# A change to a kernel

A Trainium2 kernel in raw Bass. Each change is traced through the code before it is run; then its result is given, and at the end why.

## The inputs

From the reference program:

~~~python
D_MODEL = 2048
BATCH = 1
SEQ = 256
DEPTH = 1
GRID_W = 64
D_ATTN = D_MODEL // 2
HEAD_DIM = 128
N_ATTN_HEADS = D_ATTN // HEAD_DIM
WIN_R = 8
WIN_C = 16
D_REC = D_MODEL - D_ATTN
REC_BLOCKS = 8
REC_BLOCK_W = D_REC // REC_BLOCKS
CONV_W = 4
C_RG = 8.0
D_IN_PROJ = 3 * D_ATTN + 2 * D_REC
D_FF = -(-8 * D_MODEL // (3 * 256)) * 256
D_PLE = 256
EPS = 1e-6
NEG_INF = -1e9
A_HEADS = D_MODEL // (2 * HEAD_DIM)
A_WIDTH = A_HEADS * HEAD_DIM
DILATED_PAIRS = ((128, 1), (512, 4), (2048, 16))
BLK = 128
ROPE_THETA = 500000.0
A_ROT_DIM = HEAD_DIM // 4
B_HEADS = D_MODEL // (2 * HEAD_DIM)
MLA_Q_RANK = D_MODEL // 4
MLA_KV_RANK = D_MODEL // 4
MLA_NOPE = 128
MLA_ROPE = 64
MLA_V = 128
B_WIDTH = B_HEADS * MLA_V
MIX_WIDTH = A_WIDTH + B_WIDTH
IN_SPLITS = [A_WIDTH, 2 * A_WIDTH, 3 * A_WIDTH, 3 * A_WIDTH + MLA_Q_RANK,
             3 * A_WIDTH + MLA_Q_RANK + MLA_KV_RANK]
IN_COLS = 3 * A_WIDTH + MLA_Q_RANK + MLA_KV_RANK + MLA_ROPE
PEER_HEADS = 8
PEER_N_KEYS = 128
def setup_inputs(seed=0):
    out = dict(first_inputs(seed))
    for name, value in second_inputs(seed + 1).items():
        if name != "x":
            out[name + "_2"] = value
    return out
def setup_inputs(seed=0):
    import zlib
    import numpy as np
    out = dict(_drawn_inputs(seed))
    spreads = {}
    factors = {'b_rg_a': 8.0, 'b_rg_i': 6.383, 'g_ple_pre': 3.607}
    for name, (base, spread) in spreads.items():
        noise = np.random.default_rng([zlib.crc32(name.encode()), seed]).standard_normal(out[name].shape)
        drawn = base * np.exp(spread * noise) if base else spread * noise
        out[name] = __import__('jax').numpy.asarray(drawn.astype(out[name].dtype))
    for name, factor in factors.items():
        out[name] = (out[name] * factor).astype(out[name].dtype)
    return out
~~~

## The kernel

This version passes the check below. Parts that the changes do not touch are left out, as marked.

~~~python
from contextlib import ExitStack, contextmanager
import numpy as np
import concourse.bass as bass
from concourse import mybir
ALU = mybir.AluOpType
ACT = mybir.ActivationFunctionType
AXX = mybir.AxisListType.X
F32 = mybir.dt.float32
F32R = mybir.dt.float32r
I32 = mybir.dt.int32
U32 = mybir.dt.uint32
P = 128
S = 256
T = S // P
# ... lines 15 to 91 left out
def build_program(nc, io):
    PLAN, N_CHUNKS = stream_plan()
    with ExitStack() as ctx:
# ... lines 95 to 101 left out
        def sem(name):
            if name not in sems:
                sems[name] = ctx.enter_context(nc.semaphore(name))
            return sems[name]
        ring = sb("ring", [P, SLOTS * CH])
        resid = sb("resid", [P, T, D])
        nat = sb("nat", [P, T, D])
# ... lines 109 to 113 left out
        ident = sb("ident", [P, P])
# ... lines 115 to 128 left out
        bank = [ctx.enter_context(nc.psum_tensor(f"bank{i}", [P, BAND], F32)) for i in range(8)]
# ... lines 130 to 241 left out
        for n in ("x_in", "cols_in", "consts_in", "bias_in", "rg_in", "bias_masked", "dve_step", "act_step",
                  "pool_step", "ones_set", "rms_in", "root_out", "hn_ready", "xr_padded",
# ... lines 244 to 247 left out
                  "rows_in", "h2_ready", "scores", "staged", "zeros_set", "hi_ready", "lo_ready",
# ... lines 249 to 254 left out
                  "mixed_piece", "mixed_sq", "h3_normed", "yg_gelu", "mod_u_in", "mod_u_out",
                  "down_half", "down_sq", "pgate_half", "wo_half", "x_turned", "x_hi_out",
# ... lines 257 to 326 left out
        def halves(ps):
# ... lines 328 to 347 left out
        def moving_chunk(n, out, lhs_hi, lhs_lo, first, last, halves=range(T), between=None, each=None):
            for k in range(4):
# ... lines 350 to 354 left out
                for t in halves:
# ... lines 356 to 358 left out
        def moving_high_first(pe, n, out, lhs_hi, lhs_lo, first, last, halves=range(T), each=None):
            for k in range(4):
                if each:
                    each(k)
                for t in halves:
# ... lines 364 to 368 left out
            for k in range(4):
                for t in halves:
# ... lines 371 to 377 left out
        class PacedPE:
# ... lines 379 to 388 left out
            def turn(self, h):
# ... lines 390 to 393 left out
                for kc in range(T):
                    for t in range(T):
                        m = pe.transpose(bank[6][:, kc * S + t * P:kc * S + (t + 1) * P],
                                         self.prob[:, h % 2, t, kc * P:(kc + 1) * P], ident[:, :])
# ... lines 398 to 492 left out
        def split_turn_hi(a, name, n, hi, scale):
            for k in range(n):
                a.wait_ge(sem("x_turned"), TURN_AT[name] + k + 1)
                a.activation(hi[:, k, :], bank[4 + k % 4][:, 0:S], ACT.Copy, scale=scale(k)).then_inc(
                    sem("x_hi_out"), 1)
        def mod_hi(a, steps, name, k, hi):
            ps = bank[4 + k % 4][:, 0:S]
            a.wait_ge(sem("x_turned"), TURN_AT[name] + k + 1)
# ... lines 501 to 625 left out
        def _(pe):
# ... lines 627 to 637 left out
            def x1_turn(k):
                for t in range(T):
                    m = pe.transpose(bank[4 + k % 4][:, t * P:(t + 1) * P], nat[:, t, k * P:(k + 1) * P], ident[:, :])
                m.then_inc(sem("x_turned"), 1)
# ... lines 642 to 655 left out
                    x1_turn(k + 4)
                m = paired_products(out_bank("xr", 0), ffn_hi[0][:, ks], raw_lo[0][:, ks], x1_hi[:, k, :],
                                    x1_pair(k), k == 0, k == KD - 1)
            m.then_inc(multiplied, 1)
            def gates(z, b):
                if z == 0 and b == 0:
                    pe.wait_ge(sem("rg_in"), 16)
                pe.wait_ge(sem("conv_done"), b + 1)
                n = z * RB + b
                if n >= 4:
                    pe.wait_ge(sem("gates_taken"), n - 3)
                for g in range(2):
                    m = pe.matmul(bank[4 + n % 4][:, g * S:(g + 1) * S], rg_w[:, z, g, b, :], xcT[:, b, :],
                                  start=True, stop=True)
                m.then_inc(sem("gates"), 1)
            def score1(pe, h, t, ps):
                return pe.matmul(ps, qkT[:, h, t * P:(t + 1) * P], qkT[:, NH + h, :], start=True, stop=True)
            at1 = PacedPE(pe, 0, score1, lambda kc, h: v1n[:, kc, h * HD:(h + 1) * HD], scratch1)
            for n in range(1, 24):
                if n == 1:
                    pe.wait_ge(sem("ple_copied"), 4)
                if n in (2, 3):
                    pe.wait_ge(sem("ple_copied_v"), n + 1)
                stationary_chunk(pe, ("xr", "q", "k")[n // 8], n % 8, x1_hi, x1_lo, pair=x1_pair)
                if 2 <= n < 10:
                    gates(0, n - 2)
                if n in (16, 20):
                    for b in range(4):
                        gates(1, n - 16 + b)
            for n in range(24, 32):
                c, q = (n - 24) // 4, n % 4
                wait_lo(pe, n)
                if q == 0:
                    wait_bank(pe, "v", 2 * c + 1)
                moving_chunk(n, lambda t: out_bank("v", 2 * c + t), of_half(x1_hi, 4 * q), of_half(x1_lo, 4 * q),
                             q == 0, q == 3).then_inc(multiplied, 1)
                if n == 30:
                    pe.wait_ge(sem("bias_masked"), 4)
                    pe.wait_ge(taken, out_no("v", 0))
                    pe.wait_ge(sem("gates_taken"), 2 * RB)
                    at1.scores(0)
            at1.scores(1)
            for h in range(NH):
                stationary_chunk(pe, "yg", h, x1_hi, x1_lo, between=(lambda: at1.values(h - 1)) if h else None)
                if h + 2 < NH:
                    at1.scores(h + 2)
                at1.turn(h)
            def wout_chunk(n, halves=range(T), between=None):
                i = n - N_IN
                part, c, q = i // 8, i // 2 % 4, i % 2
                if 0 in halves:
                    wait_lo(pe, n)
                    if q == 0 and i >= 6:
                        pe.wait_ge(taken, out_no("wout", 2 * (i // 2) - 4))
                hi, lo = ((heads1_hi, heads1_lo), (rec1_hi, rec1_lo))[part]
                return moving_chunk(n, lambda t: wout_bank(2 * (i // 2) + t), of_half(hi, 4 * q),
                                    of_half(lo, 4 * q), q == 0, q == 1, halves, between)
            def mean(part):
                pe.wait_ge(sem("heads_summed"), part + 1)
                for t in range(T):
                    m = pe.matmul(bank[5][:, 2 * part + t:2 * part + t + 1], conv_tmp[:, part, t * P:(t + 1) * P],
                                  ones[:, 0:1], start=True, stop=True)
                m.then_inc(sem("means"), 1)
            def ada_sum(g, acc=ada_acc):
                pe.wait_ge(sem("ada_sum"), g + 1)
                m = pe.matmul(ada_bank(g)[0:1, 0:ADA_W], ones[:, 0:1], acc, start=True, stop=True)
                m.then_inc(sem("ada_rowsum"), 1)
            pe.wait_ge(sem("at1_lo"), 4)
            pe.wait_ge(taken, out_no("wout", 0))
            wout_chunk(N_IN, between=lambda: at1.values(NH - 1)).then_inc(multiplied, 1)
            pe.wait_ge(sem("at1_lo"), NH)
            for n in range(N_IN + 1, N_IN + 13):
                if n == N_IN + 8:
                    pe.wait_ge(sem("rec_lo_out"), RB)
                wout_chunk(n).then_inc(multiplied, 1)
                if n in (N_IN + 2, N_IN + 5):
                    mean((n - N_IN) // 5)
            for n in range(N_IN + 13, N_IN + 16):
                m = wout_chunk(n, (0,))
                if n % 2:
# ... lines 736 to 753 stand in the diff
                    if high_first:
                        for k in range(KD):
                            nc.tensor.matmul(out_bank("gateup", j)[:, 0:2 * S], ffn_hi[j][:, k * P:(k + 1) * P], h3_pair(k),
                                             start=k == 0, stop=False)
                        wait_lo(pe, SPLIT_GU + j)
                        for k in range(KD):
                            m = nc.tensor.matmul(out_bank("gateup", j)[:, S:2 * S], raw_lo[j][:, k * P:(k + 1) * P],
                                                 h3_hi[:, k, :], start=False, stop=k == KD - 1)
                        m.then_inc(multiplied, 1)
                        continue
                    for k in range(KD):
                        ks = slice(k * P, (k + 1) * P)
                        if first and j == 0:
                            pe.wait_ge(sem("x_lo_out"), TURN_AT["h3"] + k + 1)
                            if k + 4 < KD:
                                h3_turn(k + 4)
                        m = paired_products(out_bank("gateup", j), ffn_hi[j % PARTS][:, ks], raw_lo[j % RAW][:, ks],
                                            h3_hi[:, k, :], h3_pair(k), k == 0, k == KD - 1)
                    m.then_inc(multiplied, 1)
            gateup_round(0, True)
            with loop(pe, KF // 4 - 1) as it:
                gateup_round(it + 1)
            pe.wait_ge(sem("mod_ready"), ADA_DOWN - 1)
            def down_chunk(m, halves=range(T)):
                half, q, c = m // (2 * HID_Q), m // 2 % HID_Q, 2 * (m // (2 * HID_Q)) + m % 2
                high_first = m == DOWN - 1 and 0 in halves
                if 0 in halves:
                    pe.wait_ge(sem("hi_ready" if high_first else "lo_ready"), SPLIT_DOWN + m + 1)
                    pe.wait_ge(sem("hid_ready"), half * HID_Q + q + 1)
                    if q == 0 and half:
                        pe.wait_ge(sem("mod_ready"), ADA_DOWN + 3)
                parts = hid_part(half * HID_Q + q)
                if high_first:
                    return moving_high_first(pe, SPLIT_DOWN + m, lambda t: down_bank(2 * c + t),
                                             lambda k, t: parts[:, 0, k, t * P:(t + 1) * P],
                                             lambda k, t: parts[:, 1, k, t * P:(t + 1) * P], False, True, halves)
                for k in range(4):
                    ks = slice(k * BAND, (k + 1) * BAND)
                    for t in halves:
                        ts = slice(t * P, (t + 1) * P)
                        i = split_products(down_bank(2 * c + t)[:, :], parts[:, 0, k, ts], parts[:, 1, k, ts],
                                           ffn_hi[m % PARTS][:, ks], raw_lo[m % RAW][:, ks],
                                           q == 0 and k == 0, q == HID_Q - 1 and k == 3)
                return i
            for m in range(DOWN - 3):
                down_chunk(m).then_inc(multiplied, 1)
                if m == 1:
                    pe.wait_ge(taken, out_no("down", 0))
                    ada_sum(ADA_DOWN - 1)
                for g in range(ADA_DOWN, ADA_FFN - 1):
                    if m == down_ada_ends(g) - 2:
                        if g >= ADA_DOWN + 3:
                            pe.wait_ge(taken, out_no("down", 4))
                        ada_sum(g)
            for m in range(DOWN - 3, DOWN):
                i = down_chunk(m, (0,))
                if m >= DOWN - 2:
                    i.then_inc(sem("down_half"), 1)
            for m in range(DOWN - 3, DOWN):
                i = down_chunk(m, (1,))
                i.then_inc(multiplied, 1)
                if m == DOWN - 3:
                    ada_sum(ADA_FFN - 1)
            pe.wait_ge(sem("mod_ready"), ADA_FFN)
            def n4_turn(k):
                pe.wait_ge(sem("resid_piece"), 8 + 4 + k // 4 + 1)
                for t in range(T):
                    m = pe.transpose(bank[4 + k % 4][:, t * P:(t + 1) * P], resid[:, t, k * P:(k + 1) * P], ident[:, :])
                m.then_inc(sem("x_turned"), 1)
            def n4_next(k):
                pe.wait_ge(sem("x_lo_out"), TURN_AT["n4"] + k + 1)
                if k + 4 < KD:
                    n4_turn(k + 4)
            def pgate_chunk(j, halves=range(T)):
                c, q = j // 4, j % 4
                if j == 4:
                    pe.wait_ge(sem("hi_ready"), SPLIT_PG + j + 1)
                    wait_bank(pe, "pgate", 2 * c + 1)
                    return moving_high_first(pe, SPLIT_PG + j, lambda t: out_bank("pgate", 2 * c + t),
                                             of_half(n4_hi, 4 * q), of_half(n4_lo, 4 * q), True, False)
                if 0 in halves:
                    wait_lo(pe, SPLIT_PG + j)
                    if q == 0:
                        wait_bank(pe, "pgate", 2 * c + 1)
                return moving_chunk(SPLIT_PG + j, lambda t: out_bank("pgate", 2 * c + t), of_half(n4_hi, 4 * q),
                                    of_half(n4_lo, 4 * q), q == 0, q == 3, halves,
                                    each=(lambda k: n4_next(4 * q + k)) if c == 0 else None)
            for k in range(4):
                n4_turn(k)
            for j in range(13):
                pgate_chunk(j).then_inc(multiplied, 1)
            ada_sum(ADA_FFN)
            for j in range(13, 16):
                m = pgate_chunk(j, (0,))
# ... lines 848 to 859 stand in the diff
                    x2_turn(k + 4)
            def x2_chunk(i, phase, j, each=None, between=None):
                c, q = j // 4, j % 4
                wait_lo(pe, SPLIT_P2 + i)
                if q == 0:
                    wait_bank(pe, phase, 2 * c + 1)
                moving_chunk(SPLIT_P2 + i, lambda t: out_bank(phase, 2 * c + t), of_half(x2_hi, 4 * q),
                             of_half(x2_lo, 4 * q), q == 0, q == 3, between=between, each=each).then_inc(multiplied, 1)
            def lat_turn(k):
                pe.wait_ge(sem("lat_ready"), 1 + k // KL)
                if k >= 4:
                    pe.wait_ge(sem("x_lo_out"), TURN_AT["n6"] + k - 3)
                for t in range(T):
                    m = pe.transpose(bank[4 + k % 4][:, t * P:(t + 1) * P], lat[:, t, k * P:(k + 1) * P], ident[:, :])
                m.then_inc(sem("x_turned"), 1)
            def head_turn(e):
                turned, tv, ta = turn_sems("tq")
                if e == 0:
                    pe.wait_ge(sem("x_lo_out"), TURN_AT["n6"] + 2 * KL)
                if e >= 4:
                    pe.wait_ge(ta if e % 2 else tv, (e - 4) // 2 + 1)
                pe.wait_ge(sem("rope_done"), 1 if e == 0 else 2 if e <= 8 else 3 if e <= 12 else 4)
                for t in range(T):
                    if e == 0:
                        m = pe.transpose(bank[4][0:64, t * P:(t + 1) * P], rot[:, t, 512:576], ident[:, :])
                    else:
                        m = pe.transpose(bank[4 + e % 4][:, t * P:(t + 1) * P], qk2[:, t, (e - 1) * P:e * P], ident[:, :])
                m.then_inc(turned, 1)
            def heads_turned(i):
                e0, e1 = TURN_CHUNK[i]
                return lambda k: head_turn(e0 + k) if e0 + k < e1 else None
            def rot_turn(b):
                turned = turn_sems("tr")[0]
                if b == 0:
                    pe.wait_ge(sem("rotq_ready"), 1)
                    pe.wait_ge(sem("at1_biased"), 2 * NH)
                if b == 2:
                    pe.wait_ge(sem("at1_pt_out"), 2 * NH)
                if b == 3:
                    pe.wait_ge(sem("at1_sq"), 2 * NH)
                    pe.wait_ge(sem("at1_lo"), 2 * NH)
                for h in (2 * b, 2 * b + 1):
                    for t in range(T):
                        m = pe.transpose(bank[4 + b][0:64, h % 2 * S + t * P:h % 2 * S + (t + 1) * P],
                                         rot[:, t, h * 64:(h + 1) * 64], ident[:, :])
                m.then_inc(turned, 1)
            def lat_pairs(i, o, k0, x_between=None):
                n = SPLIT_P2 + i
                wait_lo(pe, n)
                wait_bank(pe, "mla", o + 1)
                for s in range(4):
                    if s == 2 and x_between:
                        x_between()
                    for k in range(KL):
                        ks = slice((s * KL + k) * P, (s * KL + k + 1) * P)
                        m = split_products(out_bank("mla", o + s // 2)[:, s % 2 * S:(s % 2 + 1) * S],
                                           ffn_hi[n % PARTS][:, ks], raw_lo[n % RAW][:, ks], lat_hi[:, k0 + k, :],
                                           lat_lo[:, k0 + k, :], k == 0, k == KL - 1)
                m.then_inc(multiplied, 1)
            def lat_tokens(i, o, k0, between=None, each=None):
                wait_lo(pe, SPLIT_P2 + i)
                wait_bank(pe, "mla", o + 1)
                moving_chunk(SPLIT_P2 + i, lambda t: out_bank("mla", o + t), of_half(lat_hi, k0), of_half(lat_lo, k0),
                             True, True, between=between, each=each).then_inc(multiplied, 1)
            def score2(pe, h, t, ps):
                return pe.matmul(ps, natT[:, h, t * P:(t + 1) * P], natT[:, NH + h, :], start=True, stop=True)
            def score3(pe, h, t, ps):
                pe.matmul(ps, aux[:, 0, h * S + t * P:h * S + (t + 1) * P], aux[:, 1, h * S:(h + 1) * S],
                          start=True, stop=False)
                return pe.matmul(ps, rotT[0:64, h, t * P:(t + 1) * P], rotT[0:64, 8, :], start=False, stop=True)
            at2 = PacedPE(pe, NH, score2, lambda kc, h: v2a[:, kc, h * HD:(h + 1) * HD], scratch2)
            at3 = PacedPE(pe, 2 * NH, score3, lambda kc, h: v2n[:, kc, h * HD:(h + 1) * HD], scratch3)
            def paced_before(i):
                if OA_AT - 9 <= i < OA_AT - 1:
                    if i == 31:
                        pe.wait_ge(taken, out_no("v2", 2))
                    if i == 35:
                        pe.wait_ge(taken, out_no("mla", 0))
                    return lambda: at2.values(i - 31)
                if 43 <= i < 51:
                    return lambda: at3.values(i - 43)
                return None
            def paced_after(i):
                if i == 28:
                    pe.wait_ge(turn_sems("tq")[1], 9)
                    pe.wait_ge(turn_sems("tq")[2], 8)
                    at2.scores(0)
                if i == 29:
                    at2.scores(1)
                if 30 <= i < 38:
                    if i + 2 < 38:
                        at2.scores(i - 28)
                    at2.turn(i - 30)
                if i == 40:
                    for s in turn_sems("tr")[1:]:
                        pe.wait_ge(s, 2)
                    square_mean(2)
                    pe.wait_ge(taken, out_no("wo", 0))
                    at3.scores(0)
                if i == 41:
                    at3.scores(1)
                if 42 <= i < 50:
                    if i + 2 < 50:
                        at3.scores(i - 40)
                    at3.turn(i - 42)
                if i == 50:
                    square_mean(3)
            def square_mean(part):
                pe.wait_ge(sem("heads_summed"), part + 1)
                if part == 3:
                    pe.wait_ge(sem("at1_pt_out"), 3 * NH)
                for t in range(T):
# ... lines 972 to 979 stand in the diff
            wait_lo(pe, n)
            wait_bank(pe, "kr", 1)
            for k in range(KD):
                for t in range(T):
                    ts = slice(t * P, (t + 1) * P)
                    m = split_products(out_bank("kr", t)[:, 0:64], x2_hi[:, k, ts], x2_lo[:, k, ts],
                                       ffn_hi[n % PARTS][:, k * 64:(k + 1) * 64], raw_lo[n % RAW][:, k * 64:(k + 1) * 64],
                                       k == 0, k == KD - 1)
            m.then_inc(multiplied, 1)
            for j in range(16):
                i = QK_AT + j
                x2_chunk(i, "qk2", j, each=(lambda k: lat_turn(KL + k)) if i == 12 else
                         heads_turned(i) if i in TURN_CHUNK else None)
            for j in range(8):
                i = V_AT + j
                x2_chunk(i, "v2", j, each=heads_turned(i) if i in TURN_CHUNK else None, between=paced_before(i))
                paced_after(i)
            pe.wait_ge(sem("x_lo_out"), TURN_AT["n6"] + 2 * KL)
            lat_tokens(UQR_AT, 0, 0, between=paced_before(UQR_AT))
            paced_after(UQR_AT)
            for s_ in range(4):
                i = UQ_AT + s_
                lat_pairs(i, 2 + 2 * s_, KL * (s_ // 2), paced_before(i))
                paced_after(i)
            for c in range(2):
                i = UV_AT + c
                lat_tokens(i, 10 + 2 * c, KL, between=paced_before(i),
                           each=(lambda k: [rot_turn(b) for b in ((0, 1), (), (2,), (3,))[k]]) if c else None)
                paced_after(i)
            def wo_a_chunk(j):
                c, q = j // 2, j % 2
                wait_lo(pe, SPLIT_P2 + OA_AT + j)
                if j < 2:
                    pe.wait_ge(sem("at1_lo"), NH + 4 + 4 * j)
                if q == 0:
                    wait_bank(pe, "wo", 2 * c + 1)
                return moving_chunk(SPLIT_P2 + OA_AT + j, lambda t: out_bank("wo", 2 * c + t), of_half(mixA_hi, 4 * q),
                                    of_half(mixA_lo, 4 * q), q == 0, q == 1, between=paced_before(OA_AT + j))
            for j in range(8):
                wo_a_chunk(j).then_inc(multiplied, 1)
                paced_after(OA_AT + j)
            def wo_b_chunk(b, halves=range(T), between=None):
                c, q = OB_ORDER[b]
                if 0 in halves:
                    wait_lo(pe, SPLIT_P2 + OB_AT + b)
                    if b == 0:
                        pe.wait_ge(sem("at1_lo"), 2 * NH + 4)
                        pe.wait_ge(taken, out_no("wo", 6))
                    if b == 1:
                        pe.wait_ge(taken, out_no("wo", 8))
                    if b == 2:
                        pe.wait_ge(sem("at1_biased"), 3 * NH)
                    if b == 3:
                        pe.wait_ge(sem("at1_lo"), 3 * NH)
                    if b == 6:
                        pe.wait_ge(taken, out_no("wo", 10))
                return moving_chunk(SPLIT_P2 + OB_AT + b, lambda t: wo_b_bank(c, t), of_half(mixB_hi, 4 * (q - 2)),
                                    of_half(mixB_lo, 4 * (q - 2)), q == 2, q == 3, halves, between=between)
            for b in range(5):
                wo_b_chunk(b, between=paced_before(OB_AT + b)).then_inc(multiplied, 1)
                paced_after(OB_AT + b)
            for b in range(5, 8):
                m = wo_b_chunk(b, (0,))
                if b != 6:
# ... lines 1044 to 1056 stand in the diff
                    pe.wait_ge(taken, out_no("pq", j) + 1 + it * 8)
                    pe.wait_ge(sem("score_out"), it * 8 + j + 1)
                    for t in range(T):
                        m = pe.matmul(bank[4 + j % 2][:, t * P:(t + 1) * P], qb[:, j % 2, t * P:(t + 1) * P],
                                      subk[:, j % 2, :], start=True, stop=True)
                    m.then_inc(sem("scores"), 1)
                for j in range(8):
                    n = SPLIT_PQ + j + 8 * it
                    if n == SPLIT_PQ + 1:
                        pe.wait_ge(sem("hi_ready"), n + 1)
                        wait_bank(pe, "pq", j, it, 8)
                        for k in range(KD):
                            high_products(out_bank("pq", j)[:, 0:S], ffn_hi[n % PARTS][:, k * P:(k + 1) * P],
                                          h2_hi[:, k, :], h2_lo[:, k, :], k == 0)
                        wait_lo(pe, n)
                    else:
                        wait_lo(pe, n)
                        wait_bank(pe, "pq", j, it, 8)
                    for k in range(KD):
                        if n == SPLIT_PQ + 1:
                            m = nc.tensor.matmul(out_bank("pq", j)[:, 0:S], raw_lo[n % RAW][:, k * P:(k + 1) * P],
                                                 h2_hi[:, k, :], start=False, stop=k == KD - 1)
                            continue
                        ks = slice(k * P, (k + 1) * P)
                        if n == SPLIT_PQ:
                            pe.wait_ge(sem("x_lo_out"), TURN_AT["h2"] + k + 1)
                            if k + 4 < KD:
                                h2_turn(k + 4)
                        m = split_products(out_bank("pq", j)[:, 0:S], ffn_hi[n % PARTS][:, ks], raw_lo[n % RAW][:, ks],
                                           h2_hi[:, k, :], h2_lo[:, k, :], k == 0, k == KD - 1)
                    m.then_inc(multiplied, 1)
                    if j:
                        key_scores(j - 1)
                key_scores(7)
            pe.wait_ge(taken, out_no("pq", 16))
            def dots_of_block(j, it, first=False, paired=False):
                pe.wait_ge(sem("lo_ready"), SPLIT_EXP + j + 1 + PARTS * it)
                if not first:
                    pe.wait_ge(sem("gelu_done"), j - 3 + PARTS * it)
                for k in range(KD):
                    ks = slice(k * P, (k + 1) * P)
                    if paired:
                        m = paired_products(bank[j % 4], part_hi[j % PARTS][:, ks], part_lo[j % PARTS][:, ks],
                                            h2_hi[:, k, :], h2_pair(k), k == 0, k == KD - 1)
                    else:
                        m = split_products(bank[j % 4][:, 0:S], part_hi[j % PARTS][:, ks], part_lo[j % PARTS][:, ks],
                                           h2_hi[:, k, :], h2_lo[:, k, :], k == 0, k == KD - 1)
                m.then_inc(sem("expert_used"), 1)
            for j in range(PARTS):
                dots_of_block(j, 0, True)
            with loop(pe, SINGLE // PARTS - 1) as it:
                for j in range(PARTS):
                    dots_of_block(j + PARTS, it)
            for j in range(SINGLE, ADA_U_FIRST + 1):
                dots_of_block(j, 0, paired=True)
            for g in range(ADA_U, ADA_G):
                first = ADA_U_FIRST + 1 + (g - ADA_U) * KD
                with loop(pe, KD // PARTS) as it:
                    for j in range(PARTS):
                        dots_of_block(first + j, it, paired=True)
                dots_of_block(first + KD, 0, paired=True) if g == ADA_G - 1 else None
                ada_sum(g, ada_acc_u)
            for j in range(ADA_U_FIRST + ADA_U_STEPS + 2, NEB):
                dots_of_block(j, 0, paired=True)
            pe.wait_ge(sem("score_out"), 2 + 16)
            pe.wait_ge(sem("mod_ready"), ADA_G)
            def values_of_block(j, it, start=False, stop=False):
                pe.wait_ge(sem("lo_ready"), SPLIT_EXP + NEB + j + 1 + PARTS * it)
                if j % 2 == 0:
                    pe.wait_ge(sem("coef_ready"), j // 2 + 1 + PARTS // 2 * it)
                for t in reversed(range(T)):
                    if start and t == 0:
                        pe.wait_ge(sem("gelu_done"), NEB)
                    for c in range(D // BAND):
                        ts = slice((j % 2) * S + t * P, (j % 2) * S + (t + 1) * P)
                        cs = slice(c * BAND, (c + 1) * BAND)
                        b = j // 2 % 2
                        m = split_products(bank[4 * t + c][:, :], coef_hi[:, b, ts], coef_lo[:, b, ts],
                                           part_hi[j % PARTS][:, cs], part_lo[j % PARTS][:, cs], start, stop)
                m.then_inc(sem("expert_used"), 1)
# ... lines 1137 to 1156 left out
        def _(a):
# ... lines 1158 to 1194 left out
            for k in range(KD):
                a.wait_ge(sem("x_turned"), TURN_AT["n1"] + k + 1)
# ... lines 1197 to 1308 left out
                a.wait_ge(sem("mixed_piece"), n + 1)
                a.activation(bank[5][:, :], mixed1[:, t, c * BAND:(c + 1) * BAND], ACT.Square,
                             accum_out=ssq[:, t, c:c + 1]).then_inc(sem("mixed_sq"), 1)
                a.wait_ge(sem("mixed_sq"), n + 1)
# ... lines 1313 to 1315 left out
            def resid_squares(n0, halves=range(T), junk=bank[6][:, :]):
                for t in halves:
# ... lines 1318 to 1324 left out
            for t in range(T):
# ... lines 1326 to 1331 left out
                a.activation(nat[:, t, 1024:2048], resid[:, t, 1024:2048], ACT.Copy, scale=st[:, 16 + t:17 + t]).then_inc(
                    sem("h3_normed"), 1)
# ... lines 1334 to 1397 left out
            def n4_upper(k):
                a.wait_ge(sem("x_turned"), TURN_AT["n4"] + k + 1)
# ... lines 1400 to 1434 left out
            def n5_half(t, first, last):
                a.wait_ge(sem("root_taken"), 5 + t)
                a.activation(nat[:, t, first:last], resid[:, t, first:last], ACT.Identity, scale=st[:, 16 + t:17 + t],
                             bias=st[:, 26 + t:27 + t]).then_inc(sem("hn_ready"), 1)
# ... lines 1439 to 1469 left out
            def lat_upper(k):
                a.wait_ge(sem("x_turned"), TURN_AT["n6"] + k + 1)
# ... lines 1472 to 1541 left out
            def h2_half(t, first, last):
                a.wait_ge(sem("root_taken"), 7 + t)
                a.activation(nat[:, t, first:last], resid[:, t, first:last], ACT.Identity, scale=st[:, 16 + t:17 + t],
                             bias=st[:, 26 + t:27 + t]).then_inc(sem("h2_ready"), 1)
# ... lines 1546 to 1646 left out
        def _(v):
# ... lines 1648 to 1750 left out
            def x_sum(m):
                phase, j = ("xr", "q", "k")[m // 8], m % 8
                wait_multiplied(v, phase, j)
                v.tensor_reduce(places[m], halves(out_bank(phase, j)), AXX, ALU.add).then_inc(taken, 1)
# ... lines 1755 to 1855 left out
                v.memset(mxs[:, 0, 0:1], 0.0).then_inc(sem("mixed_piece"), 1)
# ... lines 1857 to 1884 left out
            for t in range(T):
# ... lines 1886 to 1889 left out
                v.wait_ge(sem("mixed_sq"), 6 + 2 * t)
# ... lines 1891 to 1901 left out
                v.tensor_scalar(nat[:, t, 0:1024], resid[:, t, 0:1024], st[:, 16 + t:17 + t], None, ALU.mult).then_inc(
                    sem("h3_normed"), 1)
            split_turn_lo(v, "h3", KD, h3_hi, h3_lo, gain("g_ffn_pre"))
            def summed(c, it):
                wait_multiplied(v, "gateup", c, it, 8)
                ps = out_bank("gateup", c)
                if c % 2 == 0:
                    v.wait_ge(taken, out_no("gateup", 0) + c - 2 + it * 8)
                    v.tensor_reduce(silu_g[:, c // 2 % 2, :], halves(ps), AXX, ALU.add).then_inc(
                        sem("gate_summed"), 1)
                else:
                    link(v.tensor_reduce(up_sum[:, c // 2 % 2, :], halves(ps), AXX, ALU.add))
# ... lines 1914 to 2076 left out
            v.tensor_scalar(nat[:, 1, 0:D // 2], resid[:, 1, 0:D // 2], mv[:, 1, 0:1], st[:, 17:18],
                            ALU.subtract, ALU.mult).then_inc(sem("hn_ready"), 1)
# ... lines 2079 to 2271 left out
            v.tensor_scalar(nat[:, 1, 0:D // 2], resid[:, 1, 0:D // 2], mv[:, 1, 0:1], st[:, 17:18],
                            ALU.subtract, ALU.mult).then_inc(sem("h2_ready"), 1)
# ... lines 2274 to 2418 left out
            def dots_summed(j, it=0):
                v.wait_ge(sem("expert_used"), j + 1 + PARTS * it)
                v.wait_ge(sem("gelu_done"), j - 1 + PARTS * it)
                v.tensor_reduce(dot_sum[:, j % 2, :], halves(bank[j % 4]), AXX, ALU.add).then_inc(
# ... lines 2423 to 2469 left out
        def _(g_):
            steps = Steps(g_, "pool_step")
            g_.dma_start(cols[:, :], io["cols"]).then_inc(sem("cols_in"), 16)
            g_.dma_start(ident[:, :], io["ident"]).then_inc(sem("consts_in"), 16)
# ... lines 2474 to 2651 left out
def shape_tables():
# ... lines 2653 to 2665 left out
    return {"ident": np.eye(P, dtype=np.float32), "rope": np.ascontiguousarray(rope),
# ... lines 2667 to 2678 left out
~~~

## The check

Each version is built for the chip and then run in the instruction-level simulator with its race detector on. The run must end, and the outputs must be finite and agree with the reference within bounds. A version can fail by a data race, a semaphore race, a deadlock, NaN or inf, wrong values, a read of memory that it has not written, or a refusal by the build. The simulator fills memory that was never written with NaN and refuses most reads of bytes that still belong to an earlier tile.

## Change 1, to the kernel above

~~~diff
--- before.py
+++ after.py
@@ -736,18 +736,22 @@
                     m.then_inc(sem("mixed_half"), 1)
             for n in range(N_IN + 13, N_IN + 16):
                 wout_chunk(n, (1,)).then_inc(multiplied, 1)
-            pe.wait_ge(sem("h3_normed"), 2 * T)
-            def h3_turn(k):
-                for t in range(T):
+            def h3_turn(k, halves=range(T)):
+                for t in halves:
                     m = pe.transpose(bank[4 + k % 4][:, t * P:(t + 1) * P], nat[:, t, k * P:(k + 1) * P], ident[:, :])
-                m.then_inc(sem("x_turned"), 1)
+                if 1 in halves:
+                    m.then_inc(sem("x_turned"), 1)
             def gateup_round(it, first=False):
                 for j in range(8):
                     if j == 1:
                         ada_sum(ADA_EARLY - 1 + it)
                     if first and j == 0:
+                        pe.wait_ge(sem("h3_normed"), 2)
+                        for k in range(2):
+                            h3_turn(k, (0,))
+                        pe.wait_ge(sem("h3_normed"), 2 * T)
                         for k in range(4):
-                            h3_turn(k)
+                            h3_turn(k, (1,) if k < 2 else range(T))
                     high_first = first and j == 1
                     pe.wait_ge(sem("hi_ready" if high_first else "lo_ready"), SPLIT_GU + j + 1 + 8 * it)
                     wait_bank(pe, "gateup", j, it, 8)
@@ -848,12 +852,12 @@
             m.then_inc(sem("pgate_half"), 1)
             for j in range(13, 16):
                 pgate_chunk(j, (1,)).then_inc(multiplied, 1)
-            pe.wait_ge(sem("hn_ready"), 3)
             pe.wait_ge(sem("mod_ready"), ADA_U)
-            def x2_turn(k):
-                for t in range(T):
+            def x2_turn(k, halves=range(T)):
+                for t in halves:
                     m = pe.transpose(bank[4 + k % 4][:, t * P:(t + 1) * P], nat[:, t, k * P:(k + 1) * P], ident[:, :])
-                m.then_inc(sem("x_turned"), 1)
+                if 1 in halves:
+                    m.then_inc(sem("x_turned"), 1)
             def x2_next(k):
                 pe.wait_ge(sem("x_lo_out"), TURN_AT["n5"] + k + 1)
                 if k + 4 < KD:
@@ -972,8 +976,12 @@
                     m = pe.matmul(bank[6][:, t:t + 1], pT[:, part - 2, t * P:(t + 1) * P], ones[:, 0:1],
                                   start=True, stop=True)
                 m.then_inc(sem("means"), 1)
+            pe.wait_ge(sem("hn_ready"), 1)
             for k in range(4):
-                x2_turn(k)
+                x2_turn(k, (0,))
+            pe.wait_ge(sem("hn_ready"), 3)
+            for k in range(4):
+                x2_turn(k, (1,))
             for j in range(8):
                 x2_chunk(j, "lat", j, each=(lambda k: x2_next(4 * j + k)) if j < 4 else lat_turn if j == 7 else None)
             n = SPLIT_P2 + KR_AT
@@ -1044,13 +1052,17 @@
                     m.then_inc(sem("wo_half"), 1)
             for b in range(5, 8):
                 wo_b_chunk(b, (1,)).then_inc(multiplied, 1)
+            def h2_turn(k, halves=range(T)):
+                for t in halves:
+                    m = pe.transpose(bank[4 + k % 4][:, t * P:(t + 1) * P], nat[:, t, k * P:(k + 1) * P], ident[:, :])
+                if 1 in halves:
+                    m.then_inc(sem("x_turned"), 1)
+            pe.wait_ge(sem("h2_ready"), 1)
+            for k in range(4):
+                h2_turn(k, (0,))
             pe.wait_ge(sem("h2_ready"), 3)
-            def h2_turn(k):
-                for t in range(T):
-                    m = pe.transpose(bank[4 + k % 4][:, t * P:(t + 1) * P], nat[:, t, k * P:(k + 1) * P], ident[:, :])
-                m.then_inc(sem("x_turned"), 1)
             for k in range(4):
-                h2_turn(k)
+                h2_turn(k, (1,))
             pe.wait_ge(sem("sk_in"), 16)
             for it in range(2):
                 def key_scores(j):
~~~

### Trace

1. The diff, in order.
   - h3 hunk: `h3_turn` gains `halves` and increments `x_turned` only when 1 is in `halves`. The wait `h3_normed >= 4` moves into `gateup_round`. Ahead of it stand `h3_normed >= 2` and two transposes of token half 0 into banks 4 and 5.
   - x2 definition hunk: the `hn_ready >= 3` wait leaves its place, and `x2_turn` gains `halves`.
   - x2 call hunk: `hn_ready >= 1`, four half-0 turns into banks 4 to 7, `hn_ready >= 3`, four half-1 turns.
   - h2 hunk: the same split with `h2_ready >= 1` and then 3.
   - `nat` and `ident` are read. No shape or allocation changes.

2. Counts of `x_turned`. For h3, k=0 and k=1 run with `(0,)` and give no increment, then with `(1,)` and give one each. k=2 and k=3 run with `range(T)` and give one each, so there are four, as before. A middle trip, k=4, comes from `h3_turn(k + 4)` with the default halves and gives one; the last is k=15. For x2 and h2, the four `(0,)` calls give none and the four `(1,)` calls give four; later calls use the default. The thresholds `TURN_AT[...] + k + 1` keep their meaning. In each increasing call, `m` is the half-1 transpose. It follows the half-0 transpose on the PE queue, and the Trainium skill's TensorE page states that MATMULs start and complete in program order, a transpose being a MATMUL. The increment therefore covers both halves.

3. Operands and addresses. Half 0 writes `bank[4 + k % 4][:, 0:128]`, and half 1 writes `[:, 128:256]`. These are the same fp32 slices as before, each inside one 2 KiB bank. A second transpose may clear written-bits of the bank, but clearing leaves data in place and no transpose here accumulates. This closes for the values.

4. Names and definitions. `h3_turn` is defined before `gateup_round`. `x2_turn` is defined before its later call and before `x2_next` uses it. `h2_turn` is defined before its loops. The `first and j == 0` branch alone reaches the h3 waits, so the hardware loop with `it + 1` does not repeat them.

5. Who increments `h3_normed`? ScalarE, per t: `a.activation(nat[:, t, 1024:2048], ...).then_inc(sem("h3_normed"), 1)`. VectorE, per t: `v.tensor_scalar(nat[:, t, 0:1024], ...).then_inc(sem("h3_normed"), 1)`. Call them A0, A1, D0, D1. The old wait at 4 needed all four, so their order did not matter. The new wait at 2 is a partial total over two independent engines.

6. Which pairs can make that 2? Each queue is in order, so the candidates are {D0, A0}, {D0, D1} and {A0, A1}. The intended pair is the two half-0 writers. D0 and D1 together meet the wait if ScalarE is late: nothing printed makes D1 wait for A0, since its visible wait is `mixed_sq >= 6 + 2 * t`, which counts squares. So different increments can meet this wait.

7. Does step 6 also give stale data? The two early transposes read `nat[:, 0, 0:128]` and `nat[:, 0, 128:256]`, which lie wholly in D0's slice. The first two candidate pairs contain D0. {A0, A1} would not, unless A1 needs a VectorE result issued after D0; the scale `st[:, 17:18]` suggests such a link, but lines 1326 to 1331, 1886 to 1889 and 1891 to 1901 are left out. The bytes may be right on every schedule, while the semaphore value still does not name a fixed set of increments.

8. Do banks 4 and 5 become free earlier than before? ScalarE used `bank[5][:, :]` as the output of squares, and `resid_squares` defaults to bank 6. The old wait at 4 followed all normalising. After 2, half-1 work may remain. The calls of `resid_squares` for the final pieces are left out, so whether bank 5 is still written then cannot be settled from the print. A conflict there is only possible.

9. Who increments `hn_ready`? The printed producers are ScalarE's `n5_half(t, first, last)` and VectorE's `v.tensor_scalar(nat[:, 1, 0:D // 2], ...)`. `x2_next` goes on to read every column up to k = 15 with no later `hn_ready` wait, so the count 3 must cover all of `nat`. That fits one ScalarE increment for half 0, one ScalarE increment for the upper columns of half 1, and the VectorE one for its lower columns. The calls of `n5_half` are left out, yet the VectorE producer writes only half 1.

10. Can `hn_ready >= 1` be met by the VectorE increment? The wait is meant for the ScalarE write of half 0. The ScalarE write waits for `root_taken >= 5 + t`, and after that it streams half 0: by the Trainium skill's ScalarE page, about 0.83 ns per element, near 2.1 µs for 2048 columns. VectorE's 1024 fp32 columns are shorter. No printed line has VectorE wait for that ScalarE write before `nat[:, 1, 0:1024]`. If VectorE lands first, the value 1 comes from half 1, and the transposes of `nat[:, 0, 0:512]` read columns that ScalarE may still be writing. The ambiguity of step 6 returns, now with a possible data hazard too.

11. The h2 hunk. `h2_half` on ScalarE and `v.tensor_scalar(nat[:, 1, 0:D // 2], ...)` both increment `h2_ready`, and the new `h2_ready >= 1` repeats step 10. The waits at 3 before the half-1 turns still need every producer, so they are sound.

12. Is the removed early `hn_ready >= 3` needed by anything between? Only function definitions and the `at2` and `at3` objects stand between its old place and the new one, apart from `mod_ready >= ADA_U`, which stays. No PE work loses its order there.

13. Does any new wait hang? A threshold of 1 or 2 is below totals already reached by the passing waits, and the producers of half 0 need none of the new transposes. No cycle appears.

14. Weighing. Counts, shapes and PE order hold. The fault met first is `pe.wait_ge(sem("h3_normed"), 2)`: a partial count over increments from ScalarE and VectorE that nothing printed orders, so {D0, A0} and {D0, D1} both meet it. The same form recurs at `hn_ready >= 1` and `h2_ready >= 1`, where a data race on `nat` is also possible but later. The forecast is a semaphore race, with a data race as the next most likely report. A pass would need unseen lines that order all these increments.

Verdict before the run: it fails with a semaphore race (chance of passing: 14 in 100).

### Result

The version failed with a data race.

~~~text
PsumBankConflict: PSUM bank conflict (core 0): Activation WRITE(bank5) and the earlier PE WRITE(bank5) both use PSUM bank 5, partitions 0-31, and nothing orders them: the earlier instruction is PE instruction #1878 and engine Activation is only synchronized with PE instructions through #1852.
Prior Instruction I-3259 :  PE Matmult out=[dt.float32@bank5_set:[[512, 128], [1, 128]]] in=[dt.float32@ident_set:[[128, 128], [1, 128]], dt.float32@nat_set+128:[[4096, 128], [1, 128]]] start_tensor_calc=True stop_tensor_calc=True is_transpose=True tile_size=(128, 128) tile_position=(0, 0) 
Current Instruction I-11315 : ACT Activation wait:S[mixed_piece]>=7 out=[dt.float32@bank5_set:[[512, 128], [1, 512]], dt.float32@ssq_set+6:[[8, 128], [1, 1]]] in=[dt.float32@big_set+5120:[[11264, 128], [1, 512]], 0, 1, 0] func=ActivationFunctionType.Square  update:S[mixed_sq]++1
~~~

## Trying a fix

The message pairs PE #1878, a transpose of `ident` and `nat+128` into bank 5, with ScalarE's square waiting for `mixed_piece >= 7`: n = 6, `ssq+6`. The transpose is `h3_turn(1, (0,))`. VectorE's `mixed_sq >= 6 + 2 * t` lets D0 go after six squares, so the new `h3_normed >= 2` passes on D0 and A0 while square 6 still has `bank[5][:, :]` to write. PE is ordered with nothing later on ScalarE. The old wait for 4 covered it. Before that count only bank 4 may be used, so k = 1 has to turn whole after it; moving the square's scratch instead would rest on unseen users of another bank. At `hn_ready >= 1` and `h2_ready >= 1`, VectorE's half-1 increment can stand in for ScalarE's half-0 one, so VectorE needs to wait for that first count.

~~~diff
--- before.py
+++ after.py
@@ -748,9 +748,8 @@
                     if first and j == 0:
                         pe.wait_ge(sem("h3_normed"), 2)
-                        for k in range(2):
-                            h3_turn(k, (0,))
+                        h3_turn(0, (0,))
                         pe.wait_ge(sem("h3_normed"), 2 * T)
                         for k in range(4):
-                            h3_turn(k, (1,) if k < 2 else range(T))
+                            h3_turn(k, (1,) if k == 0 else range(T))
                     high_first = first and j == 1
                     pe.wait_ge(sem("hi_ready" if high_first else "lo_ready"), SPLIT_GU + j + 1 + 8 * it)
@@ -2087,4 +2086,5 @@
             one_root(1, 1.0, EPS_LN, mv[:, 1, 1:2])
             normed(1)
+            v.wait_ge(sem("hn_ready"), 1)
             v.tensor_scalar(nat[:, 1, 0:D // 2], resid[:, 1, 0:D // 2], mv[:, 1, 0:1], st[:, 17:18],
                             ALU.subtract, ALU.mult).then_inc(sem("hn_ready"), 1)
@@ -2282,4 +2282,5 @@
             norm1(1)
             scales2(1, None)
+            v.wait_ge(sem("h2_ready"), 1)
             v.tensor_scalar(nat[:, 1, 0:D // 2], resid[:, 1, 0:D // 2], mv[:, 1, 0:1], st[:, 17:18],
                             ALU.subtract, ALU.mult).then_inc(sem("h2_ready"), 1)
~~~

Bank 5 is left to ScalarE until all four `h3_normed` increments are in; increments of `x_turned` stay four. At the other two places count 1 then names the ScalarE write of half 0, likely the first call of `n5_half` and `h2_half`, and the rest come after it. The new waits should not deadlock, since that write needs only earlier `root_taken` counts. The main risk is a hidden ScalarE scratch write into banks 4 to 7 during the early x2 or h2 turns. Chance of passing: 62 in 100.

The patched version passed the check.

The run shows that leaving bank 5 untouched until `h3_normed` is 4 is enough for the check; the transpose itself needs only that the last square has finished. No chip run was made. That hunk cures the reported fault and gives up the early turn of k = 1. The two VectorE waits are ones that no message called for: "can stand in" is a guess at left-out lines, and neither wait was tested alone. "only bank 4 may be used" is too wide: the message rules out bank 5. "PE is ordered with nothing later on ScalarE" misreads it: Activation is synchronized with PE only through #1852.

## Why change 1 failed

The deciding rule is that two engines sharing a PSUM bank and quadrant need an order; the Trainium skill's PSUM page and the message both give it. Before the change, the wait at 4 included VectorE's half-1 increment, which needs `mixed_sq` 8, so every square had finished. That ScalarE's half-0 write precedes the seventh square is inferred, since its place is left out.

A chip would be harmed. The page gives `PSUM_COLLISION` for a TensorE write against a ScalarE write in one bank and quadrant. Even without overlap in time, a later 512-column square would overwrite the turned half 0 before `x_turned` counts it.

The trace in hindsight. Step 8 raised bank 5, then set it aside as "only possible" because calls of `resid_squares` are left out. The printed `ACT.Square` into `bank[5][:, :]` and `v.wait_ge(sem("mixed_sq"), 6 + 2 * t)` already showed the risk.

Step 6 dismissed that wait as one that "counts squares". It ties VectorE's half-1 write to the last square. With the queue order inferred from the message, ScalarE's half-0 write comes first, so {D0, D1} cannot meet the value 2. The claim in step 7 that the value names no fixed set of increments leans on the same reading. Step 14 therefore named the wrong fault.

Steps 10 and 11 took unordered increments from the lack of a printed wait, although the lines that could order them are left out. The failing run stopped before it could settle them. The patched version adds a VectorE wait at each place, so its pass does not show that either race existed.

To carry over. When a wait before a PSUM write is lowered to a partial count, list every engine that still uses that bank, junk outputs of `Square` included, and check that the smaller count implies each has finished.
